# A change to a kernel

A Trainium2 kernel in raw Bass. Each change is traced through the code before it is run; then its result is given, and at the end why.

## The inputs

From the reference program:

~~~python
D_MODEL = 1024
BATCH = 1
SEQ = 256
DEPTH = 1
NSA_WIDTH = D_MODEL // 2
POOL_WIDTH = D_MODEL // 4
SGU_WIDTH = D_MODEL // 4
MIX_WIDTH = NSA_WIDTH + POOL_WIDTH + SGU_WIDTH
NSA_HEADS = 8
NSA_KV_GROUPS = 2
HEADS_PER_GROUP = NSA_HEADS // NSA_KV_GROUPS
HEAD_DIM = NSA_WIDTH // NSA_HEADS
KV_WIDTH = NSA_KV_GROUPS * HEAD_DIM
GATE_WIDTH = NSA_HEADS * 3
CMP_STRIDE = 16
CMP_LEN = 2 * CMP_STRIDE
CMP_HIDDEN = 2 * HEAD_DIM
SEL_BLOCK = 64
SEL_TOPK = 16
N_LOCAL_SEL = 2
SEL_RATIO = SEL_BLOCK // CMP_STRIDE
SEL_AGG = (1.0, 2.0, 2.0, 2.0, 1.0)
FORCE_SCORE = 1e9
WINDOW = 512
Q_BLOCK = 128
REL_BUCKETS = 32
REL_MAX_DIST = 1024
POOL_WINDOWS = (2, 4, 8, 16)
POOL_GROUPS = len(POOL_WINDOWS)
POOL_CH = POOL_WIDTH // POOL_GROUPS
SGU_GROUPS = 4
SGU_CH = SGU_WIDTH // SGU_GROUPS
SGU_CHUNK = 128
IN_WIDTHS = (NSA_WIDTH, KV_WIDTH, KV_WIDTH, KV_WIDTH, KV_WIDTH, KV_WIDTH, KV_WIDTH,
             GATE_WIDTH, POOL_WIDTH, SGU_WIDTH, SGU_WIDTH)
MEM_LEN = 256
def setup_inputs(seed=0):
    out = dict(first_inputs(seed))
    for name, value in second_inputs(seed + 1).items():
        if name != "x":
            out[name + "_2"] = value
    return out
def setup_inputs(seed=0):
    import zlib
    import numpy as np
    out = dict(_drawn_inputs(seed))
    spreads = {}
    factors = {'cmp_b1': 8.0,
     'cmp_b2': 8.0,
     'sgu_norm_b': 8.0,
     'conv_b': 6.864,
     'mlstm_head_norm_w_2': 7.432}
    for name, (base, spread) in spreads.items():
        noise = np.random.default_rng([zlib.crc32(name.encode()), seed]).standard_normal(out[name].shape)
        drawn = base * np.exp(spread * noise) if base else spread * noise
        out[name] = __import__('jax').numpy.asarray(drawn.astype(out[name].dtype))
    for name, factor in factors.items():
        out[name] = (out[name] * factor).astype(out[name].dtype)
    return out
~~~

## The kernel

This version passes the check below. Parts that the changes do not touch are left out, as marked.

~~~python
from contextlib import ExitStack
import concourse.bass as bass
from concourse import mybir
F32 = mybir.dt.float32
F32R = mybir.dt.float32r
ALU = mybir.AluOpType
ACT = mybir.ActivationFunctionType
AX = mybir.AxisListType
P = 128
S = 256
META = 16
T = META + S
D = 1024
KT = D // P
HEADS, GROUPS, HD = 8, 2, 64
NCMP = 15
CSTRIDE = 16
CMP_FIRST = P // CSTRIDE - 1
FFN_TILES = 22
E_TILES = 16
GELU_HEAD = 1
MEM_HEADS = 4
# ... lines 23 to 28 stand in the diff
           ("pool", 2), ("mk", 8), ("sgu_mix", 0), ("pool_mix", 0), ("w_out", 8), ("mv", 4), ("mq", 8), ("mv2", 4),
           ("mo", 8), ("up", 44), ("down", 24), ("conv_in", 64), ("conv_out", 16), ("lgates", 1), ("lk", 8),
           ("lq", 8), ("lv", 16), ("oz", 32), ("lout", 16)]
CHUNK = {}
NCHUNKS = 0
for _name, _n in _LAYOUT:
    CHUNK[_name] = NCHUNKS
    NCHUNKS += _n
_TILES = dict(sgu_v=1, cmp=1, vsw=1, sgu_mix=1, pool_mix=2, mv=2, mv2=2, down=8, conv_out=8, lout=2)
TILE = {}
_t = 0
for _name, _n in _LAYOUT:
    TILE[_name] = _t
# ... lines 42 to 53 left out
NORM_X, NORM_MEM, NORM_MIX, NORM_X1, NORM_MEMOUT, NORM_X2, NORM_FFN, NORM_H0, NORM_H1, NORM_FINAL = range(10)
PRE_X, PRE_H1 = range(2)
RAW_X1, RAW_X2, RAW_H0, RAW_H1 = range(4)
ACT_MEM = 4
ACT_FFN = ACT_MEM + MEM_HEADS
# ... lines 59 to 65 stand in the diff
def span(k, w):
    return slice(k * w, (k + 1) * w) if isinstance(k, int) else bass.ds(k * w, w)
class Chain:
    def __init__(self, eng, sem):
        self.eng, self.sem, self.count = eng, sem, 0
        self.earlier = 0
    def begin_round(self, i, notes):
        self.earlier, self.body_end = notes * i, self.count + notes
    def end_rounds(self, rounds, notes):
        assert self.count == self.body_end
        self.earlier, self.count = 0, self.count + notes * (rounds - 1)
# ... lines 77 to 80 left out
    def wait(self):
        self.eng.wait_ge(self.sem, self.count + self.earlier)
    def link(self, ins):
        self.note(ins)
        self.wait()
def build(nc, weights, x_in, mem_in, meta_in, params, final_gain, rel_bias, onehot, out, bias_rows):
    with ExitStack() as ctx:
        def sb(name, shape, dt=F32):
            return ctx.enter_context(nc.sbuf_tensor(name, shape, dt))
        def sem(name):
            return ctx.enter_context(nc.semaphore(name))
# ... lines 92 to 96 left out
        XR = sb("XR", [P, KT, T])
# ... lines 98 to 101 left out
        AH = sb("AH", [P, E_TILES * T], F32R)
        AL = sb("AL", [P, E_TILES * T], F32R)
        cst = sb("cst", [P, NCOLS])
        ident = sb("ident", [P, P])
        ones_d = sb("ones_d", [P, P])
        ones_h = sb("ones_h", [P, P])
# ... lines 108 to 114 stand in the diff
        rb = sb("rb", [33, HEADS])
        sel = sb("sel", [LHEADS, LHEADS, P])
        small = sb("small", [P, 160])
        AR = sb("AR", [P, 12200])
        def col(name, i=0, w=1):
            return cst[:, COL[name] + i:COL[name] + i + w]
# ... lines 121 to 132 left out
        bias = ar(0, HEADS, S)
# ... lines 134 to 158 left out
        mv = ar(11532, 2, 2)
        rs2 = ar(11536, 2)
        mx4 = ar(11540, 4)
        sm4 = ar(11544, 4)
        rc4 = ar(11548, 4)
        t512 = ar(11552, 512)
        ch = ar(4096, S)
        SS = sb("SS", [P, T])
        final_row = ar(3584, D)
        scaled = ar(0, 2, 512)
        final = ar(1024, 2, D)
        squares = [ar(at, 512) for at in (3072, 4608, 5120, 5632)]
        sqv = SQ[:, :, :].rearrange("p a b -> p (a b)")
# ... lines 172 to 194 left out
        lk = yv.rearrange("p (a b) -> p a b", a=KT)
# ... lines 196 to 218 left out
        acol = small[:, 0:12].rearrange("p (a b) -> p a b", a=3)
        ACC = [psum("acc0", 512), psum("acc1", 512)]
# ... lines 221 to 226 stand in the diff
            sem("rf_zero"), sem("sum_ready"), sem("cmp_hidden"), sem("cmp_copied"), sem("rest_pool"))
        rel_loaded = sem("rel_loaded")
        bias_stored, bias_loaded, out_stored = sem("bias_stored"), sem("bias_loaded"), sem("out_stored")
        weights_loaded = [sem(f"weights_loaded{s}") for s in range(SLOTS)]
        hi_ready, lo_ready, chunk_done = sem("hi_ready"), sem("lo_ready"), sem("chunk_done")
        evacuated = [sem("evacuated0"), sem("evacuated1")]
# ... lines 233 to 238 stand in the diff
        normed, normed_hi, normed_lo = sem("normed"), sem("normed_hi"), sem("normed_lo")
        mem_normed, mem_hi, mem_lo = sem("mem_normed"), sem("mem_hi"), sem("mem_lo")
        rstd_ready = sem("rstd_ready")
# ... lines 242 to 273 left out
        def wait_evacuated(eng, t, i=0):
            eng.wait_ge(evacuated[t % 2], t // 2 + 1 + 2 * i)
        def wait_chunk(eng, n, i=0):
            eng.wait_ge(chunk_done, n + 1 + 4 * i)
        def freed(ins, t):
            ins.then_inc(evacuated[t % 2], 1)
        def wait_y(eng, update):
            eng.wait_ge(y_ready, 7 * update + 7)
            wait_evacuated(eng, TILE[("w_out", "mo", "down")[update]] + KT - 1)
        def a_hi(k, w=S):
            return AH[:, span(k, w)]
# ... lines 285 to 291 stand in the diff
            return lambda k: part[:, (8 + k) * T + lo:(9 + k) * T]
        def l_out(part, k):
            if k < 8:
                return (XH if part is AH else XL)[:, k, 0:S]
# ... lines 296 to 302 left out
        def _(sp):
            sp.dma_start(rb[0:32, :], rel_bias).then_inc(rel_loaded, 16)
            sp.dma_start(hot[0:33, :], onehot).then_inc(rel_loaded, 16)
            for c in range(2):
                sp.dma_start(XR[:, 4 * c:4 * c + 4, META:T], x_in[:, 4 * c:4 * c + 4, :]).then_inc(x_loaded[c], 16)
# ... lines 308 to 330 left out
        def _(pool):
# ... lines 332 to 340 left out
            def sum_pairs(count, lo):
                for k in range(0, KT, 2):
                    pool.wait_ge(sq_ready, 8 * count + k + 2)
                    nc.gpsimd.tensor_tensor(SQ[:, k, lo:T], SQ[:, k, lo:T], SQ[:, k + 1, lo:T], ALU.add).then_inc(pair_summed, 1)
            def rest(pre, lo, h, l):
                for k in range(1, KT, 2):
                    pool.wait_ge(normed_hi, 8 * pre + k + 1)
                    nc.gpsimd.tensor_tensor(l(k), SQ[:, k, lo:T], h(k).bitcast(F32), ALU.subtract).then_inc(rest_pool, 1)
            nc.gpsimd.memset(ones_d[:, :], 1.0 / D).then_inc(consts_ready, 1)
            nc.gpsimd.memset(ones_h[:, :], 1.0 / 512).then_inc(consts_ready, 1)
            nc.gpsimd.memset(ones_1[:, :], 1.0).then_inc(consts_ready, 1)
            chain.link(nc.gpsimd.memset(ident[:, :], 0.0))
            chain.link(nc.gpsimd.memset(sel[:, :, :], 0.0))
            nc.gpsimd.affine_select(out=ident[:, :], in_=ident[:, :], compare_op=ALU.not_equal, fill=1.0, base=0,
# ... lines 355 to 361 stand in the diff
            pool.wait_ge(mem_sq, 1)
            for half in (4, 2, 1):
                ins = nc.gpsimd.tensor_tensor(KTm[:, 0:half, :], KTm[:, 0:half, :], KTm[:, half:2 * half, :], ALU.add)
# ... lines 365 to 373 left out
            nc.gpsimd.affine_select(out=sw, in_=sw, compare_op=ALU.is_ge, fill=0.0, base=0,
                                    pattern=[[0, 4], [1, P]], channel_multiplier=-1).then_inc(sgu_masked, 1)
# ... lines 376 to 412 left out
            with pool.Fori(0, E_TILES) as i:
                pool.wait_ge(c_conv, i + 1)
                nc.gpsimd.tensor_tensor(Yc, Yc, rstd[:, :], ALU.mult).then_inc(c_scaled, 1)
            sum_squares(lambda m: pool.wait_ge(sq_ready, SQ_H1 + m + 1), 0)
            rest(PRE_H1, 0, l_in(AH, 0), l_in(AL, 0))
            def l_mask(h):
                pool.wait_ge(l_decay, 2 * h + 1)
                for s, (keys, first, at) in enumerate(L_KEYS):
                    w = min(keys, S - first) if s else P - META
                    nc.gpsimd.affine_select(out=Dl[0:keys, at:at + w], in_=Dl[0:keys, at:at + w], compare_op=ALU.is_ge, fill=0.0,
                                            base=0 if s else META, pattern=[[1, w]], channel_multiplier=-1).then_inc(l_masked, 1)
            l_mask(0)
            for h in range(LHEADS):
# ... lines 426 to 428 left out
                nc.gpsimd.tensor_tensor(sqh[:, 0:2, :], sqh[:, 0:2, :], sqh[:, 2:4, :], ALU.add).then_inc(l_summed, 1)
# ... lines 430 to 432 left out
        def _(act):
            chain = Chain(act, act_steps)
            def hi(n, i=0):
# ... lines 436 to 438 left out
                nc.scalar.activation(w_hi[:, n % SLOTS, :], raw[:, n % SLOTS, :], ACT.Copy).then_inc(hi_ready, 1)
            def ahead(n, i=0):
                if n + AHEAD < NCHUNKS:
# ... lines 442 to 452 stand in the diff
            def wait_x(update, k):
                act.wait_ge(x_updated, KT // 2 * update + k // 2 + 1)
            def raw_to_hi(lo, u, gain):
                dst = raw_parts(lo)[0]
                for k in range(KT):
                    wait_x(u, k)
                    nc.scalar.activation(dst(k), XR[:, k, lo:T], ACT.Copy, scale=col(gain, k)).then_inc(raw_hi, 1)
            def square_x(lo, update):
                for k in range(0, KT, 2):
                    wait_x(update, k + 1)
                    nc.scalar.activation(SQ[:, k:k + 2, lo:T], XR[:, k:k + 2, lo:T], ACT.Square).then_inc(sq_ready, 2)
            def to_y(t, m, gain, n):
                if m == KT // 2:
                    load_root()
                if m == KT - 1:
                    wait_chunk(act, n)
                    nc.scalar.activation(SQ[:, m, META:T], acc(t)[:, 0:S], ACT.Square).then_inc(last_sq, 1)
                    freed(nc.scalar.activation(Y[:, m, META:T], acc(t)[:, 0:S], ACT.Copy, scale=col(gain, m)), t)
                else:
                    wait_chunk(act, n)
# ... lines 473 to 486 stand in the diff
                to_hi(PRE_X, META, raw_parts(META)[0], k)
            hi(3)
            act.wait_ge(bias_vec, 1)
            nc.scalar.activation(vec[0:HEADS, :], OB[0][0:HEADS, :], ACT.Copy).then_inc(bias_copied, 1)
            n, t = CHUNK["kc"], TILE["kc"]
            wait_chunk(act, n)
            for g in range(GROUPS):
                src = acc(t)[g * HD:(g + 1) * HD, 0:S]
# ... lines 495 to 507 left out
            act.wait_ge(stat_ready, NORM_MEM + 1)
            nc.scalar.activation(root_m[:, 0:S], PTB[:, 0:S], ACT.Sqrt, bias=eps_col).then_inc(root_ready, 1)
# ... lines 510 to 554 left out
            for h in range(HEADS):
# ... lines 556 to 559 left out
                for b in range(4):
                    lo, w = (P * b, P) if b < 2 else (S * (b - 1), S)
# ... lines 562 to 580 left out
                if h == 0:
                    act.wait_ge(mem_normed, 1)
                    nc.scalar.activation(MH[:, :, :], mem_raw, ACT.Copy).then_inc(mem_hi, 1)
                act.wait_ge(turned, h + 1)
                nc.scalar.activation(PTx[:, :, :], PTB[:, :].rearrange("p (b t) -> p b t", b=2)[:, :, 0:384],
                                     ACT.Copy).then_inc(copied, 1)
                fill_act(h)
            for j in range(2):
                wait_evacuated(act, TILE["pool_mix"])
                wait_evacuated(act, TILE["pool_mix"] + 1)
                nc.scalar.activation(a_hi(4 + j), t512[:, j * S:(j + 1) * S], ACT.Copy).then_inc(mix_hi, 1)
            for j in range(2):
                act.wait_ge(sgu_gated, 1)
                nc.scalar.activation(a_hi(6 + j), vg[:, j, :], ACT.Copy).then_inc(mix_hi, 1)
# ... lines 595 to 599 left out
            def v_act(name, q):
                n, t = CHUNK[name] + 2 * q, TILE[name] + q
                wait_chunk(act, n + 1)
                h = q + (2 if name == "mv2" else 0)
# ... lines 604 to 610 stand in the diff
            ahead(CHUNK["mv"] + 2)
# ... lines 612 to 618 stand in the diff
                    act.wait_ge(m_turned, h - 1)
                for b in range(2):
                    last = nc.scalar.activation(Em[:, h % 2, b, :], SC[:, (h % 2) * 512 + b * S:(h % 2) * 512 + (b + 1) * S],
                                                ACT.Exp, bias=small[:, 16 + 2 * h + b:17 + 2 * h + b],
# ... lines 623 to 626 left out
            def m_copy(h):
# ... lines 628 to 630 left out
                nc.scalar.activation(PTm[:, h % 2, :, :], PTB[:, (h % 2) * 512:(h % 2) * 512 + 512].rearrange("p (m t) -> p m t", m=2),
                                     ACT.Copy).then_inc(m_copied, 1)
            def m_hi(h):
                act.wait_ge(m_outs, h + 1)
                nc.scalar.activation(AH[:, 2 * h * S:(2 * h + 2) * S], OB[h % 2][:, :], ACT.Copy).then_inc(act_hi, 1)
# ... lines 636 to 656 left out
            for m in range(KT):
# ... lines 658 to 667 stand in the diff
                    n, t = CHUNK["up"] + 2 * p + v, TILE["up"] + 2 * p + v
                    ahead(n, i)
                    wait_evacuated(act, t, i)
                    nc.scalar.activation((Gt, Vt)[v][:, p % 2, :], Ut[:, v, :], ACT.Identity, bias=taps[:, span(p + 2 * i, 1), 4 * v + 3],
                                         scale=taps[:, span(p + 2 * i, 1), 4 * v + 2]).then_inc(f_init, 1)
# ... lines 673 to 677 left out
            def ffn_hidden(p, i, dst):
                act.wait_ge(act_ready, p + 1 + 2 * i)
                nc.scalar.activation(dst, Ft[:, p % 2, :], ACT.Copy).then_inc(act_hi, 1)
# ... lines 681 to 688 left out
            for m in range(KT):
                n, t = CHUNK["down"] + 3 * m, TILE["down"] + m
# ... lines 691 to 701 stand in the diff
                    ahead(n + c, i)
# ... lines 703 to 706 left out
                nc.scalar.activation(a_hi(i, T), Fc, ACT.Copy).then_inc(act_hi, 1)
            with act.Fori(0, E_TILES) as i:
                conv_act(i)
            for m in range(KT):
                n, t = CHUNK["conv_out"] + 2 * m, TILE["conv_out"] + m
                ahead(n)
                ahead(n + 1)
# ... lines 714 to 720 stand in the diff
                ahead(CHUNK["lk"] + m)
                to_hi(PRE_H1, 0, l_in(AH, 0), m)
            for m in range(KT):
                ahead(CHUNK["lq"] + m)
                if m == 0:
                    wait_evacuated(act, TILE["lgates"])
                    nc.scalar.activation(gx[0:36, :], gx[0:36, :], ACT.Identity, bias=col("gate_b")[0:36]).then_inc(g_raw, 1)
# ... lines 728 to 730 left out
                    nc.scalar.activation(gl[32:36, :], ge[32:36, :], ACT.Ln, bias=ones_1[32:36, 0:1]).then_inc(g_ln, 1)
            def decay(h):
# ... lines 733 to 737 left out
                for s, (keys, first, at) in enumerate(L_KEYS):
                    last = nc.scalar.activation(Dl[0:keys, at:at + S - first], PTB[0:keys, first:S], ACT.Exp,
                                                bias=acol[0:keys, s, h:h + 1])
# ... lines 741 to 784 left out
            def square_half(i):
# ... lines 786 to 789 left out
                src = acc(TILE["lout"] + i)[:, :] if i < 2 else SC[:, span(i - 2, 512)]
# ... lines 791 to 796 left out
            for b in range(2):
                chain.link(square_half(2 + b))
                act.wait_ge(half_based, 1)
                nc.scalar.activation(small[:, 46 + b:47 + b], small[:, 42 + b:43 + b], ACT.Sqrt, bias=small[:, 44 + b:45 + b],
                                     scale=1.0 / D).then_inc(final_root, 1)
            for b in range(2):
                act.wait_ge(final_rstd, b + 1)
# ... lines 804 to 819 stand in the diff
                for _ in range(products):
                    nc.tensor.matmul(SC[:, 0:P], ones_d[:, :], ident[:, :], start=True, stop=True)
            def begin(n, t, first, i=0):
# ... lines 823 to 834 stand in the diff
                    nc.tensor.matmul(acc(t)[:, 0:w], wh, xh(k), start=(k0 == 0 and k == order[0]), stop=False)
                    nc.tensor.matmul(acc(t)[:, 0:w], wh, xl(k), start=False, stop=False)
                    last = nc.tensor.matmul(acc(t)[:, 0:w], wl, xh(k), start=False, stop=(k0 + nk == total and k == order[-1]))
                last.then_inc(chunk_done, 1)
# ... lines 839 to 841 left out
            def pair_tokens(n, t, xh, xl, between=None):
                begin(n + 1, t, True)
# ... lines 844 to 856 stand in the diff
            def xl(k):
                return XL[:, k, META:T]
            def xha(k):
                return XH[:, k, :]
            def xla(k):
# ... lines 862 to 872 stand in the diff
            pair_tokens(CHUNK["vsw"], TILE["vsw"], xh, xl)
            chunk(CHUNK["ks"], TILE["ks"], xh, xl, S)
            chunk(CHUNK["kw"], TILE["kw"], xh, xl, S)
            pe.wait_ge(mem_summed, 1)
            nc.tensor.matmul(PTB[:, 0:S], ones_d[:, :], KTm[:, 0, :], start=True, stop=True).then_inc(stat_ready, 1)
            pe.wait_ge(cmp_in, 2)
            for c in range(2):
# ... lines 880 to 882 left out
                for k in range(KT):
                    j, cols = KT * c + k, slice(k * P, (k + 1) * P)
                    rows = slice(2048 + 64 * j, 2048 + 64 * (j + 1))
# ... lines 886 to 891 left out
            pe.wait_ge(root_ready, 1)
            pe.wait_ge(bias_copied, 1)
            nc.tensor.transpose(OB[1][:, 0:32], ch[0:32, 0:P], ident[0:32, 0:32])
            nc.tensor.transpose(OB[0][:, 0:32], ch[32:64, P:S], ident[32:64, 32:64]).then_inc(cmp_hidden, 1)
# ... lines 896 to 943 left out
            def qk(h):
# ... lines 945 to 951 left out
                for b in range(2):
                    for c in range(2):
                        rows = slice(c * HD, (c + 1) * HD)
# ... lines 955 to 988 left out
            def mem_h(k):
                return MH[:, k, :]
            def mem_l(k):
# ... lines 992 to 1023 left out
            for m in range(KT):
                chunk(CHUNK["w_out"] + m, TILE["w_out"] + m, a_hi, a_lo, S, ready=mix_ready if m == 0 else None,
# ... lines 1026 to 1032 stand in the diff
                for j in (2 * h, 2 * h + 1):
                    wait_evacuated(pe, TILE["mq"] + j)
# ... lines 1035 to 1051 left out
            def m_pv(h):
# ... lines 1053 to 1057 left out
                for v in range(2):
                    for m in range(2):
                        last = nc.tensor.matmul(OB[h % 2][:, v * S:(v + 1) * S], VM[:, 2 * h + v, m, :], PTm[:, h % 2, m, :],
# ... lines 1061 to 1067 stand in the diff
                    m_qk(0)
                if m == 4:
# ... lines 1070 to 1085 left out
            for m in range(KT):
                chunk(CHUNK["mo"] + m, TILE["mo"] + m, a_hi, a_lo, S,
# ... lines 1088 to 1096 stand in the diff
            with pe.Fori(1, FFN_TILES // 2) as i:
                ffn_pe(i)
            for m in range(KT):
                for c in range(3):
                    chunk(CHUNK["down"] + 3 * m + c, TILE["down"] + m, ffn_hi, ffn_lo, S, k0=8 * c,
                          nk=min(8, FFN_TILES - 8 * c), total=FFN_TILES,
# ... lines 1103 to 1111 stand in the diff
            with pe.Fori(1, E_TILES) as i:
                conv_pe(i)
            for m in range(KT):
                for c in range(2):
                    chunk(CHUNK["conv_out"] + 2 * m + c, TILE["conv_out"] + m, lambda k: a_hi(k, T), lambda k: a_lo(k, T), T,
                          k0=8 * c, total=E_TILES, ready=(lambda k: pe.wait_ge(act_lo, ACT_CONV + k + 1)) if m == 0 else None)
# ... lines 1118 to 1124 stand in the diff
                    pe.wait_ge(g_rows, 3)
                    for s, (lo, w) in enumerate(((0, P), (P, P), (2 * P, META))):
                        last = nc.tensor.transpose(OB[0][0:w, 4 * s:4 * s + 4], gA[0:LHEADS, lo:lo + w], ident[0:LHEADS, 0:LHEADS])
                    last.then_inc(g_turned, 1)
            def l_qk(h):
                if h == 0:
                    wait_evacuated(pe, TILE["lk"] + 7)
# ... lines 1132 to 1193 left out
            def rows_product(n, o, x, j, b, last):
                w = n % SLOTS
                hi, lo = (p(j)[:, b * P:(b + 1) * P] for p in x)
# ... lines 1197 to 1222 left out
        def _(dve):
            chain = Chain(dve, vec_steps)
            V = nc.vector
            def lo(n, i=0):
                dve.wait_ge(hi_ready, n + 1 + 4 * i)
                s = n % SLOTS
                V.tensor_tensor(w_lo[:, s, :], raw[:, s, :], w_hi[:, s, :].bitcast(F32), ALU.subtract).then_inc(lo_ready, 1)
# ... lines 1230 to 1242 stand in the diff
                    dve.wait_ge(normed_hi, 8 * pre + k + 1)
                    V.tensor_tensor(l(k), SQ[:, k, a:T], h(k).bitcast(F32), ALU.subtract).then_inc(normed_lo, 1)
            def raw_rest(u, gain, a, k):
                dve.wait_ge(raw_hi, 8 * u + k + 1)
# ... lines 1247 to 1275 stand in the diff
            n, t = CHUNK["vc"], TILE["vc"]
            wait_chunk(dve, n)
            for g in range(GROUPS):
                src = acc(t)[g * HD:(g + 1) * HD, 0:S]
# ... lines 1280 to 1291 left out
            for v in range(2):
                for g in range(GROUPS):
                    src = KC2[:, v, g, :].rearrange("p (c l) -> p l c", l=CSTRIDE)
# ... lines 1295 to 1300 left out
            V.tensor_copy(AH[:, 2048:3072], rf).then_inc(cmp_in, 1)
# ... lines 1302 to 1329 left out
            for g in range(GROUPS):
                rows = slice(g * HD, (g + 1) * HD)
# ... lines 1332 to 1410 left out
            def fill_late(h):
# ... lines 1412 to 1419 left out
                if h == HEADS - 1:
# ... lines 1421 to 1429 left out
                    for r in range(2):
                        t, rows = TILE["pool_mix"] + r, slice(r * HD, (r + 1) * HD)
# ... lines 1432 to 1488 left out
            ahead(CHUNK["mv"])
# ... lines 1490 to 1496 stand in the diff
                                AX.X, ALU.max, negate=True).then_inc(m_max, 1)
# ... lines 1498 to 1529 left out
            m_lo(3)
# ... lines 1531 to 1537 stand in the diff
                    n, t = CHUNK["up"] + 2 * p + v, TILE["up"] + 2 * p + v
                    wait_chunk(dve, n, i)
                    if not first:
# ... lines 1541 to 1547 left out
            def ffn_taps(p, v, i):
                dst = (Gt, Vt)[v][:, p % 2, :]
# ... lines 1550 to 1552 left out
                V.scalar_tensor_tensor(out=dst[:, 2:S], in0=Ut[:, v, 0:S - 2], scalar=taps[:, span(p + 2 * i, 1), 4 * v],
                                       in1=dst[:, 2:S], op0=ALU.mult, op1=ALU.add).then_inc(u_tapped, 1)
# ... lines 1555 to 1562 left out
            ffn_taps(FFN_TILES - 1, 1, 0)
# ... lines 1564 to 1570 stand in the diff
            base_hi = ACT_CONV
            def conv_dve(i):
                n, t = CHUNK["conv_in"], TILE["conv_in"]
# ... lines 1574 to 1582 left out
                V.scalar_tensor_tensor(out=Yc, in0=CX[:, 0:T], scalar=ctaps[:, span(i, 1), 0], in1=Yc, op0=ALU.mult, op1=ALU.add).then_inc(c_conv, 1)
# ... lines 1584 to 1601 left out
            for m in range(KT):
                n, t = CHUNK["conv_out"] + 2 * m, TILE["conv_out"] + m
                ahead(n)
                wait_chunk(dve, n + 1)
# ... lines 1606 to 1625 stand in the diff
                freed(V.tensor_scalar(lq[:, m, :], acc(t)[:, 0:S], S ** -0.5, None, ALU.mult), t)
# ... lines 1627 to 1733 left out
def _pack_weights(np, a):
# ... lines 1735 to 1743 left out
    def deep(w):
        rows = [w[r:r + D] for r in range(0, w.shape[0], D)]
# ... lines 1746 to 1759 left out
    mv = lin(a["w_mv"][0])
    parts += lin(a["w_mk"][0]) + lin(a["w_out"][0]) + pairs_of("mv", mv[0:4]) + lin(a["w_mq"][0]) + pairs_of("mv2", mv[4:8])
    parts += lin(a["w_mo"][0])
    up = a["w_up"][0]
# ... lines 1764 to 1771 left out
    lq, lk, lv, lo, lz, lg = np.split(a["mlstm_in_w_2"][0], [1024, 2048, 4096, 6144, 8192], axis=1)
# ... lines 1773 to 1797 left out
    sb = a["sgu_b"][0]
# ... lines 1799 to 1847 left out
~~~

## The check

Each version is built for the chip and then run in the instruction-level simulator with its race detector on. The run must end, and the outputs must be finite and agree with the reference within bounds. A version can fail by a data race, a semaphore race, a deadlock, NaN or inf, wrong values, a read of memory that it has not written, or a refusal by the build. The simulator fills memory that was never written with NaN and refuses most reads of bytes that still belong to an earlier tile. The race detector takes semaphore waits and drains, with what follows from them, as order. Queue order serves between TensorE's matmuls and transposes, except in the row-tile case below; on another engine it does not order a compute instruction's write after an earlier compute instruction's read, whatever the distance. It also counts as data races, when nothing orders them, two engines on one PSUM bank and 32-partition quadrant, reads included; two matmuls from different row tiles of one tiling mode into one bank and quadrant; and two Pool instructions in which different Q7 cores both read or both write the same 16 partitions, the cores being counted from each operand's start partition. A wait on an engine's compute instruction covers its earlier compute instructions. Most reads of SBUF or PSUM bytes last written under another tensor's name are refused, padding included.

## Change 1, to the kernel above

~~~diff
--- before.py
+++ after.py
@@ -23,6 +23,8 @@
 LHEADS = 4
 EPS = 1e-6
 MASKED = -1.0e30
+STRIPS = 4
+STRIP = P // STRIPS
 SLOTS = 4
 AHEAD = SLOTS - 1
 _LAYOUT = [("kc", 1), ("vc", 1), ("vsw", 2), ("ks", 1), ("kw", 1), ("cmp", 4), ("q", 4), ("gates", 1), ("sgu_v", 2), ("sgu_u", 2),
@@ -59,7 +61,7 @@
 ACT_CONV = ACT_FFN + FFN_TILES
 ACT_LSTM = ACT_CONV + E_TILES
 SQ_H1, SQ_FINAL = 32, 40
-WARM = 28
+WARM, WARM_SPREAD = 7, 20
 WARM_START, WARM_X = 10, 12
 L_KEYS = ((P, 0, 0), (P, P - META, S), (META, S - META, 2 * S - P + META))
 L_PROBS = 2 * S - P + 2 * META
@@ -108,7 +110,7 @@
         ones_1 = sb("ones_1", [P, P])
         Y = sb("Y", [P, KT, T])
         SQ = sb("SQ", [P, KT, T])
-        root = sb("root", [P, T])
+        root = sb("root", [P, T // STRIPS])
         rstd = sb("rstd", [P, T])
         root_m = sb("root_m", [P, T])
         rstd_m = sb("rstd_m", [P, T])
@@ -221,6 +223,9 @@
         SC = psum("scores", 1024)
         PTB = psum("turned", 1024)
         OB = [psum("outs0", 512), psum("outs1", 512)]
+        spread_at = P
+        def spread(w):
+            return OB[1][:, spread_at:spread_at + w]
         x_loaded = [sem("x_loaded0"), sem("x_loaded1")]
         meta_loaded, mem_loaded, params_loaded, gains_loaded = sem("meta_loaded"), sem("mem_loaded"), sem("params_loaded"), sem("gains_loaded")
         rf_zero, sum_ready, cmp_hidden, cmp_copied, rest_pool = (
@@ -233,6 +238,7 @@
         consts_ready = sem("consts_ready")
         sgu_masked = sem("sgu_masked")
         sq_ready, stat_ready, root_ready = sem("sq_ready"), sem("stat_ready"), sem("root_ready")
+        inverted, rstd_spread = sem("inverted"), sem("rstd_spread")
         mem_sq, last_sq, mem_summed, pair_summed, l_summed = sem("mem_sq"), sem("last_sq"), sem("mem_summed"), sem("pair_summed"), sem("l_summed")
         raw_hi, raw_lo, squared_rstd, u_tapped = sem("raw_hi"), sem("raw_lo"), sem("squared_rstd"), sem("u_tapped")
         c_conv, c_scaled = sem("c_conv"), sem("c_scaled")
@@ -285,7 +291,7 @@
         def a_lo(k, w=S):
             return AL[:, span(k, w)]
         def wait_rstd(eng, e):
-            eng.wait_ge(rstd_ready, max(e, 1))
+            eng.wait_ge(rstd_ready, (NORM_X1, NORM_X2, NORM_H0, NORM_H1).index(e) + 1)
         def raw_parts(lo):
             return (lambda k: XH[:, k, lo:T]), (lambda k: XL[:, k, lo:T])
         def l_in(part, lo):
@@ -355,7 +361,7 @@
                                     pattern=[[-1, P]], channel_multiplier=1).then_inc(consts_ready, 1)
             nc.gpsimd.affine_select(out=sel[:, :, :], in_=sel[:, :, :], compare_op=ALU.not_equal, fill=1.0, base=0,
                                     pattern=[[-1, LHEADS], [0, P]], channel_multiplier=1).then_inc(consts_ready, 1)
-            pool.wait_ge(consts_ready, 7)
+            pool.wait_ge(consts_ready, 8)
             nc.gpsimd.memset(AR[:, 2048:3072], 0.0).then_inc(rf_zero, 1)
             sum_pairs(0, META)
             rest(PRE_X, META, *raw_parts(META))
@@ -442,11 +448,15 @@
                     hi(n + AHEAD, i)
             def load_root():
                 nc.scalar.activation(small[:, 157:158], eps_col, ACT.Sqrt)
-            def take_root(e, w, lo, dst=root, loaded=False):
+            def take_root(e, w, loaded=False):
                 if not loaded:
                     load_root()
                 act.wait_ge(stat_ready, e + 1)
-                nc.scalar.activation(dst[:, lo:T], OB[1][:, 0:w], ACT.Sqrt, bias=eps_col).then_inc(root_ready, 1)
+                nc.scalar.activation(root[:, 0:w // STRIPS], OB[1][:, 0:w // STRIPS], ACT.Sqrt, bias=small[:, 159:160],
+                                     scale=1.0 / STRIP ** 2).then_inc(root_ready, 1)
+            def keep_rstd(e, w):
+                act.wait_ge(rstd_spread, max(e, 1))
+                nc.scalar.activation(rstd[:, T - w:T], spread(w), ACT.Copy).then_inc(rstd_ready, 1)
             def to_hi(pre, lo, dst, k):
                 act.wait_ge(normed, 8 * pre + k + 1)
                 nc.scalar.activation(dst(k), SQ[:, k, lo:T], ACT.Copy).then_inc(normed_hi, 1)
@@ -473,14 +483,14 @@
                     nc.scalar.activation(Y[:, m, META:T], acc(t)[:, 0:S], ACT.Copy, scale=col(gain, m)).then_inc(y_ready, 1)
                     freed(nc.scalar.activation(SQ[:, m, META:T], acc(t)[:, 0:S], ACT.Square), t)
             eps_col = small[:, 158:159]
-            act.wait_ge(consts_ready, 7)
+            act.wait_ge(consts_ready, 8)
             nc.scalar.activation(small[:, 156:157], eps_col, ACT.Square)
             for k in range(0, KT, 2):
                 if k % 4 == 0:
                     act.wait_ge(x_loaded[k // 4], 16)
                 nc.scalar.activation(SQ[:, k:k + 2, META:T], XR[:, k:k + 2, META:T], ACT.Square).then_inc(sq_ready, 2)
             hi(0)
-            take_root(NORM_X, S, META)
+            take_root(NORM_X, S)
             hi(1)
             hi(2)
             for k in range(KT):
@@ -604,7 +614,7 @@
                 freed(nc.scalar.activation(VM[:, 2 * h:2 * h + 2, :, :].rearrange("p r b c -> p b r c"),
                                            acc(t)[:, :].rearrange("p (b r c) -> p b r c", b=2, r=2), ACT.Copy), t)
             ahead(CHUNK["mv"])
-            take_root(NORM_MIX, S, META, loaded=True)
+            take_root(NORM_MIX, S, loaded=True)
             ahead(CHUNK["mv"] + 1)
             raw_to_hi(META, RAW_X1, "g_mem_pre")
             v_act("mv", 0)
@@ -612,7 +622,8 @@
             square_x(META, 0)
             v_act("mv", 1)
             ahead(CHUNK["mv"] + 3)
-            take_root(NORM_X1, S, META)
+            take_root(NORM_X1, S)
+            keep_rstd(NORM_X1, S)
             def m_exp(h):
                 act.wait_ge(m_max, h + 1)
                 if h >= 2:
@@ -658,10 +669,11 @@
                 n, t = CHUNK["mo"] + m, TILE["mo"] + m
                 ahead(n)
                 to_y(t, m, "g_mem_post", n)
-            take_root(NORM_MEMOUT, S, META, loaded=True)
+            take_root(NORM_MEMOUT, S, loaded=True)
             raw_to_hi(META, RAW_X2, "g_ffn_pre")
             square_x(META, 1)
-            take_root(NORM_X2, S, META)
+            take_root(NORM_X2, S)
+            keep_rstd(NORM_X2, S)
             taps = col("ffn_conv", 0, 176).rearrange("p (a b) -> p a b", b=8)
             def ffn_act(p, i, hidden):
                 for v in range(2):
@@ -691,11 +703,12 @@
                 for c in range(3):
                     ahead(n + c)
                 to_y(t, m, "g_ffn_post", n + 2)
-            take_root(NORM_FFN, S, META, loaded=True)
+            take_root(NORM_FFN, S, loaded=True)
             act.wait_ge(meta_loaded, 16)
             raw_to_hi(0, RAW_H0, "g_conv")
             square_x(0, 2)
-            take_root(NORM_H0, T, 0)
+            take_root(NORM_H0, T)
+            keep_rstd(NORM_H0, T)
             def conv_act(i):
                 n, t = CHUNK["conv_in"], TILE["conv_in"]
                 for c in range(3):
@@ -714,7 +727,8 @@
                 wait_evacuated(act, t)
                 nc.scalar.activation(XH[:, m, :], XR[:, m, :], ACT.Copy, scale=col("g_mlstm", m)).then_inc(raw_hi, 1)
                 nc.scalar.activation(SQ[:, m, :], XR[:, m, :], ACT.Square).then_inc(sq_ready, 1)
-            take_root(NORM_H1, T, 0)
+            take_root(NORM_H1, T)
+            keep_rstd(NORM_H1, T)
             n, t = CHUNK["lgates"], TILE["lgates"]
             ahead(n)
             for m in range(KT):
@@ -804,16 +818,30 @@
                 nc.scalar.activation(final[:, b, 0:512], scaled[:, b, :], ACT.Copy, scale=small[:, 48 + b:49 + b]).then_inc(final_ready[b], 1)
         @block.tensor
         def _(pe):
+            def sum_strips(src, w, start, stop):
+                w //= STRIPS
+                for r in range(STRIPS):
+                    last = nc.tensor.matmul(OB[1][r * STRIP:(r + 1) * STRIP, 0:w], ones_d[:, 0:STRIP], src[:, r * w:(r + 1) * w],
+                                            start=start, stop=stop)
+                return last
+            def spread_rstd(e, w):
+                pe.wait_ge(inverted, max(e, 1))
+                w //= STRIPS
+                for r in range(STRIPS):
+                    rows = slice(r * STRIP, (r + 1) * STRIP)
+                    last = nc.tensor.matmul(OB[1][:, spread_at + r * w:spread_at + (r + 1) * w], ones_d[rows, :], root[rows, 0:w],
+                                            start=True, stop=True)
+                last.then_inc(rstd_spread, 1)
             def stat_x(e, count, w):
                 for k in range(0, KT, 2):
                     pe.wait_ge(pair_summed, 4 * count + k // 2 + 1)
-                    last = nc.tensor.matmul(OB[1][:, 0:w], ones_d[:, :], SQ[:, k, T - w:T], start=(k == 0), stop=(k == KT - 2))
+                    last = sum_strips(SQ[:, k, T - w:T], w, k == 0, k == KT - 2)
                 last.then_inc(stat_ready, 1)
             def stat_sum(e, count, last_ready, w):
                 pe.wait_ge(sum_ready, count)
-                nc.tensor.matmul(OB[1][:, 0:w], ones_d[:, :], SS[:, T - w:T], start=True, stop=False)
+                sum_strips(SS[:, T - w:T], w, True, False)
                 last_ready()
-                nc.tensor.matmul(OB[1][:, 0:w], ones_d[:, :], SQ[:, KT - 1, T - w:T], start=False, stop=True).then_inc(stat_ready, 1)
+                sum_strips(SQ[:, KT - 1, T - w:T], w, False, True).then_inc(stat_ready, 1)
             def stat_y(e, count):
                 stat_sum(e, count, lambda: pe.wait_ge(last_sq, count), S)
             def keep_warm(products):
@@ -823,12 +851,14 @@
                 pe.wait_ge(lo_ready, n + 1 + 4 * i)
                 if first and t >= 2:
                     pe.wait_ge(evacuated[t % 2], t // 2 + 2 * i)
-            def chunk(n, t, xh, xl, w, i=0, k0=0, nk=KT, total=KT, ready=None, order=None):
+            def chunk(n, t, xh, xl, w, i=0, k0=0, nk=KT, total=KT, ready=None, order=None, between=None):
                 begin(n, t, k0 == 0, i)
                 s = n % SLOTS
                 order = order or range(k0, k0 + nk)
                 for k in order:
                     j = k - k0
+                    if between and j == KT // 2:
+                        between()
                     if ready:
                         ready(k)
                     wh, wl = w_hi[:, s, j * P:(j + 1) * P], w_lo[:, s, j * P:(j + 1) * P]
@@ -844,13 +874,13 @@
                 for b in range(2):
                     o = acc(t)[:, b * S:(b + 1) * S].rearrange("p (r c) -> p r c", r=2)
                     for k in range(KT):
+                        if between and b == 0 and k == KT // 2:
+                            between()
                         cols = slice(k * P, (k + 1) * P)
                         wh, wl = slots(w_hi, n, cols), slots(w_lo, n, cols)
                         nc.tensor.matmul(o, xh(k)[:, b * P:(b + 1) * P], wh, start=(k == 0), stop=False)
                         nc.tensor.matmul(o, xl(k)[:, b * P:(b + 1) * P], wh, start=False, stop=False)
                         last = nc.tensor.matmul(o, xh(k)[:, b * P:(b + 1) * P], wl, start=False, stop=(k == KT - 1))
-                    if b == 0 and between:
-                        between()
                 last.then_inc(chunk_done, 2)
             def xh(k):
                 return XH[:, k, META:T]
@@ -862,11 +892,13 @@
                 return XL[:, k, :]
             def pre_ready(pre):
                 return lambda k: pe.wait_ge((normed_lo, rest_pool)[k % 2], 4 * pre + k // 2 + 1)
-            pe.wait_ge(consts_ready, 7)
+            pe.wait_ge(consts_ready, 8)
             keep_warm(WARM_START)
             stat_x(NORM_X, 0, S)
             pe.wait_ge(rel_loaded, 32)
             nc.tensor.matmul(OB[0][0:HEADS, :], rb[:, :], hot[0:33, :], start=True, stop=True).then_inc(bias_vec, 1)
+            keep_warm(WARM_X)
+            spread_rstd(NORM_X, S)
             keep_warm(WARM_X)
             chunk(CHUNK["kc"], TILE["kc"], xh, xl, S, ready=pre_ready(PRE_X))
             chunk(CHUNK["vc"], TILE["vc"], xh, xl, S)
@@ -1026,7 +1058,7 @@
                       order=(0, 1, 2, 4, 5, 6, 7, 3) if m == 0 else None)
             stat_y(NORM_MIX, 1)
             for q in range(2):
-                pair_tokens(CHUNK["mv"] + 2 * q, TILE["mv"] + q, mem_h, mem_l)
+                pair_tokens(CHUNK["mv"] + 2 * q, TILE["mv"] + q, mem_h, mem_l, (lambda: spread_rstd(NORM_MIX, S)) if q == 0 else None)
             def raw_ready(u):
                 return lambda k: pe.wait_ge(raw_lo, 8 * u + k + 1)
             def m_qk(h):
@@ -1061,7 +1093,8 @@
                                                 start=(m == 0), stop=(m == 1))
                 last.then_inc(m_outs, 1)
             for m in range(KT):
-                chunk(CHUNK["mq"] + m, TILE["mq"] + m, xh, xl, S, ready=raw_ready(RAW_X1) if m == 0 else None)
+                chunk(CHUNK["mq"] + m, TILE["mq"] + m, xh, xl, S, ready=raw_ready(RAW_X1) if m == 0 else None,
+                      between=(lambda: spread_rstd(NORM_X1, S)) if m == 1 else None)
                 if m == 0:
                     stat_x(NORM_X1, 1, S)
                 if m == 2:
@@ -1088,9 +1121,12 @@
                       ready=(lambda k: pe.wait_ge(act_lo, ACT_MEM + k // 2 + 1)) if m == 0 else None)
             stat_y(NORM_MEMOUT, 2)
             keep_warm(WARM)
+            spread_rstd(NORM_MEMOUT, S)
+            keep_warm(WARM_SPREAD)
             def ffn_pe(i, first=False):
                 for r in range(4):
-                    chunk(CHUNK["up"] + r, TILE["up"] + r, xh, xl, S, i=i, ready=raw_ready(RAW_X2) if first and r == 0 else None)
+                    chunk(CHUNK["up"] + r, TILE["up"] + r, xh, xl, S, i=i, ready=raw_ready(RAW_X2) if first and r == 0 else None,
+                          between=(lambda: spread_rstd(NORM_X2, S)) if first and r == 1 else None)
                     if first and r == 0:
                         stat_x(NORM_X2, 2, S)
             ffn_pe(0, True)
@@ -1103,9 +1139,12 @@
                           ready=(lambda k: pe.wait_ge(act_lo, ACT_FFN + k + 1)) if m == 0 else None)
             stat_y(NORM_FFN, 3)
             keep_warm(WARM)
+            spread_rstd(NORM_FFN, S)
+            keep_warm(WARM_SPREAD)
             def conv_pe(i, first=False):
                 for r in range(4):
-                    chunk(CHUNK["conv_in"] + r, TILE["conv_in"] + r, xha, xla, T, i=i, ready=raw_ready(RAW_H0) if first and r == 0 else None)
+                    chunk(CHUNK["conv_in"] + r, TILE["conv_in"] + r, xha, xla, T, i=i, ready=raw_ready(RAW_H0) if first and r == 0 else None,
+                          between=(lambda: spread_rstd(NORM_H0, T)) if first and r == 1 else None)
                     if first and r == 0:
                         stat_x(NORM_H0, 3, T)
             conv_pe(0, True)
@@ -1118,7 +1157,7 @@
             chunk(CHUNK["lgates"], TILE["lgates"], xha, xla, T, ready=raw_ready(RAW_H1))
             stat_sum(NORM_H1, 4, lambda: pe.wait_ge(sq_ready, SQ_H1 + KT), T)
             for m in range(KT):
-                chunk(CHUNK["lk"] + m, TILE["lk"] + m, xha, xla, T)
+                chunk(CHUNK["lk"] + m, TILE["lk"] + m, xha, xla, T, between=(lambda: spread_rstd(NORM_H1, T)) if m == 0 else None)
             for m in range(KT):
                 chunk(CHUNK["lq"] + m, TILE["lq"] + m, l_in(AH, META), l_in(AL, META), S, ready=pre_ready(PRE_H1) if m == 0 else None)
                 if m == 5:
@@ -1230,13 +1269,14 @@
             def ahead(n, i=0):
                 if n + AHEAD < NCHUNKS:
                     lo(n + AHEAD, i)
-            def reciprocal_root(e, a):
+            def invert_root(e, w):
                 dve.wait_ge(root_ready, e + 1)
-                V.reciprocal(rstd[:, a:T], root[:, a:T]).then_inc(rstd_ready, 1)
-                wait_rstd(dve, e)
-            def apply_norm(pre, gain, a, h, l, k):
+                V.reciprocal(root[:, 0:w // STRIPS], root[:, 0:w // STRIPS]).then_inc(inverted, 1)
+            def wait_spread(e):
+                dve.wait_ge(rstd_spread, max(e, 1))
+            def apply_norm(pre, gain, a, r, h, l, k):
                 if k < KT:
-                    V.scalar_tensor_tensor(out=SQ[:, k, a:T], in0=XR[:, k, a:T], scalar=col(gain, k), in1=rstd[:, a:T],
+                    V.scalar_tensor_tensor(out=SQ[:, k, a:T], in0=XR[:, k, a:T], scalar=col(gain, k), in1=r,
                                            op0=ALU.mult, op1=ALU.mult).then_inc(normed, 1)
                 k -= 2
                 if k >= 0 and k % 2 == 0:
@@ -1247,29 +1287,42 @@
                 V.scalar_tensor_tensor(out=XL[:, k, a:T], in0=XR[:, k, a:T], scalar=col(gain, k),
                                        in1=XH[:, k, a:T].bitcast(F32), op0=ALU.mult, op1=ALU.subtract).then_inc(raw_lo, 1)
             def post_norm(e, update, gain, a, between=None):
-                reciprocal_root(e, META)
+                invert_root(e, S)
                 wait_y(dve, update)
+                wait_spread(e)
                 scaled = chain.count
-                for k in range(0, KT, 2):
+                def scale(k):
                     chain.note(V.tensor_tensor(Y[:, k:k + 2, META:T], Y[:, k:k + 2, META:T],
-                                               rstd[:, META:T].unsqueeze(1).to_broadcast([P, 2, S]), ALU.mult))
-                    if k:
-                        add(k - 2, update, scaled)
-                add(KT - 2, update, scaled)
+                                               spread(S).unsqueeze(1).to_broadcast([P, 2, S]), ALU.mult))
+                def rest(k):
+                    raw_rest(update, gain, a, k)
+                    raw_rest(update, gain, a, k + 1)
+                scale(0)
+                scale(2)
+                add(0, update, scaled)
+                scale(4)
+                add(2, update, scaled)
+                rest(0)
+                scale(6)
+                add(4, update, scaled)
+                rest(2)
+                add(6, update, scaled)
                 if between:
                     between()
-                for k in range(KT):
-                    raw_rest(update, gain, a, k)
+                rest(4)
+                rest(6)
             def add(k, update, scaled):
                 dve.wait_ge(vec_steps, scaled + k // 2 + 1)
                 V.tensor_tensor(XR[:, k:k + 2, META:T], XR[:, k:k + 2, META:T], Y[:, k:k + 2, META:T], ALU.add).then_inc(x_updated, 1)
             V.memset(rb[32:33, :], MASKED).then_inc(consts_ready, 1)
             V.memset(small[:, 158:159], EPS).then_inc(consts_ready, 1)
+            V.memset(small[:, 159:160], EPS / STRIP ** 2).then_inc(consts_ready, 1)
             lo(0)
             dve.wait_ge(gains_loaded, 16)
-            reciprocal_root(NORM_X, META)
+            invert_root(NORM_X, S)
+            wait_spread(NORM_X)
             for k in range(KT + 1):
-                apply_norm(PRE_X, "g_mix_pre", META, *raw_parts(META), k)
+                apply_norm(PRE_X, "g_mix_pre", META, spread(S), *raw_parts(META), k)
             lo(1)
             lo(2)
             ahead(CHUNK["kc"])
@@ -1490,7 +1543,8 @@
             post_norm(NORM_MIX, 0, "g_mem_pre", META, lambda: ahead(CHUNK["mv"] + 1))
             for c in range(2, 4):
                 ahead(CHUNK["mv"] + c)
-            reciprocal_root(NORM_X1, META)
+            invert_root(NORM_X1, S)
+            wait_rstd(dve, NORM_X1)
             def m_maximum(h):
                 dve.wait_ge(m_scores, h + 1)
                 V.tensor_reduce(small[:, 16 + 2 * h:18 + 2 * h], SC[:, (h % 2) * 512:(h % 2) * 512 + 512].rearrange("p (b m) -> p b m", b=2),
@@ -1531,7 +1585,8 @@
             for m in range(KT):
                 ahead(CHUNK["mo"] + m)
             post_norm(NORM_MEMOUT, 1, "g_ffn_pre", META)
-            reciprocal_root(NORM_X2, META)
+            invert_root(NORM_X2, S)
+            wait_rstd(dve, NORM_X2)
             taps = col("ffn_conv", 0, 176).rearrange("p (a b) -> p a b", b=8)
             def ffn_dve(p, i, first=False):
                 for v in range(2):
@@ -1564,7 +1619,8 @@
             for c in range(24):
                 ahead(CHUNK["down"] + c)
             post_norm(NORM_FFN, 2, "g_conv", 0)
-            reciprocal_root(NORM_H0, 0)
+            invert_root(NORM_H0, T)
+            wait_rstd(dve, NORM_H0)
             V.tensor_tensor(rstd2, rstd[:, :], rstd[:, :], ALU.mult).then_inc(squared_rstd, 1)
             ctaps = col("conv_taps", 0, 48).rearrange("p (a b) -> p a b", b=3)
             chain.link(V.memset(CX[:, 0:2], 0.0))
@@ -1606,20 +1662,21 @@
                 freed(V.tensor_tensor(XR[:, m, :], acc(t)[:, 0:T], XR[:, m, :], ALU.add), t)
                 ahead(n + 1)
                 raw_rest(RAW_H1, "g_mlstm", 0, m)
-            reciprocal_root(NORM_H1, 0)
+            invert_root(NORM_H1, T)
+            wait_rstd(dve, NORM_H1)
             def lk_tiles(first, end):
                 for m in range(first, end):
                     n, t = CHUNK["lk"] + m, TILE["lk"] + m
                     wait_chunk(dve, n)
                     freed(V.tensor_tensor(lk[:, m, :], acc(t)[:, 0:T], rstd[:, :], ALU.mult), t)
-                    apply_norm(PRE_H1, "g_mlstm", 0, l_in(AH, 0), l_in(AL, 0), m)
+                    apply_norm(PRE_H1, "g_mlstm", 0, rstd[:, :], l_in(AH, 0), l_in(AL, 0), m)
                     ahead(n)
             n, t = CHUNK["lgates"], TILE["lgates"]
             wait_chunk(dve, n)
             freed(V.tensor_tensor(gx[0:36, :], acc(t)[0:36, 0:T], rstd[0:36, :], ALU.mult), t)
             ahead(n)
             lk_tiles(0, KT)
-            apply_norm(PRE_H1, "g_mlstm", 0, l_in(AH, 0), l_in(AL, 0), KT)
+            apply_norm(PRE_H1, "g_mlstm", 0, rstd[:, :], l_in(AH, 0), l_in(AL, 0), KT)
             for m in range(KT):
                 n, t = CHUNK["lq"] + m, TILE["lq"] + m
                 wait_chunk(dve, n)
~~~

### Trace

1. The hunks, in order.
- Constants: `STRIPS = 4`, `STRIP = 32`; `WARM, WARM_SPREAD = 7, 20`.
- `root` shrinks to `[P, T // STRIPS]` = [128, 68].
- `spread(w)` is `OB[1][:, 128:128+w]`; `OB[1]` is a PSUM tensor of 512 columns.
- New semaphores `inverted`, `rstd_spread`; `wait_rstd` counts only X1, X2, H0, H1.
- `consts_ready` waits go from 7 to 8 on Pool, ACT and PE; DVE adds a memset of `small[:, 159:160]`.
- ACT: `take_root` reads `OB[1][:, 0:w//4]` into `root`; `keep_rstd` copies `spread(w)` into `rstd`, after X1, X2, H0, H1.
- PE: `sum_strips` and `spread_rstd` are new; `stat_x` and `stat_sum` use `sum_strips`; `chunk` gains `between`; the `between` of `pair_tokens` moves to `b == 0, k == 4`; eight calls of `spread_rstd`.
- DVE: `invert_root` inverts `root` in place; `wait_spread`; `apply_norm` takes `r`; `post_norm` reads `spread(S)` and interleaves `scale`, `add`, `rest`.

2. `consts_ready`. Pool increments five times (`ones_d`, `ones_h`, `ones_1`, two `affine_select`), DVE twice before the change: 7. The new memset makes 8, which matches the three waits.

3. Shapes. `OB[1]` holds 512 fp32 per partition, 2 KiB, one bank. For w = S the strip width is 64, for w = T it is 68. The sums occupy columns 0:68 at most; the spread occupies 128:384 or 128:400. Both fit, they are disjoint in columns, and they share that single bank.

4. `sum_strips`. For r = 0, 1, 3 with w = 64: outputs `OB[1][0:32, 0:64]`, `[32:64, 0:64]`, `[96:128, 0:64]`; stationary `ones_d[:, 0:32]`, moving `src[:, 0:64]`, `[:, 64:128]`, `[:, 192:256]`. Both operands start at partition 0 with 128 rows, so these are column tiles. Do four groups with `start=True` in one bank clear each other's bits? The Trainium skill, PSUM — Partial Sum Buffer, states that a first matmul clears bits over its bank only on the quadrants it writes, and that column tiles may share a bank on disjoint partitions. Each strip owns one quadrant, so the accumulation over k = 0, 2, 4, 6 is sound.

5. Values. Quadrant r of `OB[1]` holds the mean square m of tokens r·w to (r+1)·w. `take_root` gives sqrt(m/1024 + EPS/1024) = sqrt(m + EPS)/32, since `STRIP ** 2` = 1024. The reciprocal is 32/sqrt(m + EPS). The spread sums 32 rows times 1/1024: 32 · 32/1024 = 1, giving 1/sqrt(m + EPS). The column order r·w + j matches the token order. The arithmetic is right.

6. `inverted` and `rstd_spread`. `invert_root` runs for X, MIX, X1, MEMOUT, X2, FFN, H0, H1, reaching 1 to 8. `max(e, 1)` with e = 0, 2, 3, 4, 5, 6, 7, 8 gives 1, 2, 3, 4, 5, 6, 7, 8. `spread_rstd` is called in the same order, so `rstd_spread` matches as well. `keep_rstd` increments `rstd_ready` four times and `wait_rstd` asks for 1 to 4. Other users of `rstd_ready` in the left-out lines cannot be checked.

7. `spread_rstd(NORM_X, S)`, the first call, after `pe.wait_ge(inverted, 1)`. The matmul is `nc.tensor.matmul(OB[1][:, spread_at + r * w:spread_at + (r + 1) * w], ones_d[rows, :], root[rows, 0:w], start=True, stop=True)`.
- r = 0: operands on partitions 0:32, output `OB[1][:, 128:192]`.
- r = 1: operands on 32:64, output `[:, 192:256]`.
- r = 2: operands on 64:96, output `[:, 256:320]`.
- r = 3: operands on 96:128, output `[:, 320:384]`.
The Trainium skill, TensorE: Matmul & The Clock Gate, states that the row tile position follows the start partition of the two SBUF operands. So the four matmuls are row tiles (0,0), (32,0), (64,0), (96,0), each K = 32, M = 128, all in one tiling mode. Each output spans all 128 partitions, hence all four quadrants of the one bank of `OB[1]`.

8. Does anything order these four matmuls? The only wait stands before the loop, and only `last` carries an increment; between r = 0 and r = 1 there is no wait and no drain. The Trainium skill, PSUM — Partial Sum Buffer, states that different row tiles cannot access one bank at the same time, that software must synchronise them, and that two such writes into one bank and quadrant raise the collision error. The check withholds queue order across row tiles and counts this pair as a data race. Disjoint columns do not help, since the unit is bank and quadrant. The passing code's own row-tiled transposes, `ch[0:32, ...]` and `ch[32:64, ...]`, go to `OB[1]` and `OB[0]`, two different banks. The conflict here lies in program order alone and occurs on every schedule.

9. Is step 7 reached? PE needs `consts_ready` 8, `pair_summed` 1 to 4, `rel_loaded` 32, then `inverted` 1. ACT runs `hi(0)`, then `take_root` on `stat_ready` 1. DVE runs `lo(0)` on `hi_ready` 1, waits for `gains_loaded`, then `invert_root` on `root_ready` 1. None of these waits on anything after the spread, so no cycle forms. `root[:, 0:64]` is written on all 128 partitions by ACT before DVE reads it, and `small[:, 159:160]` is covered by the wait for 8. ACT's read of `OB[1]` is ordered before the spread through `root_ready` and `inverted`.

10. Operand legality. `apply_norm` takes `in1=spread(S)` from PSUM with `XR` and the scalar in SBUF: one PSUM tensor input. `scale` has one PSUM input as well. The in-place reciprocal overlaps its operand fully. `keep_rstd` reads PSUM on ACT, which is allowed. Operand starts at 0, 32, 64, 96 are the permitted tile positions. The printed lines give no ground for a refusal by the build.

11. Later accesses to `OB[1]`. DVE's reads of the first spread end with `normed` 8; `to_hi`, `rest_pool` and `pre_ready` carry that to PE before the transpose into `OB[1][:, 0:32]`. In `post_norm(NORM_MIX)` the last `scale(6)` is awaited by `add(6)` on `vec_steps`, and `raw_lo` 8 follows, which chunk `mq` 0 waits for before `stat_x(NORM_X1)`. `keep_rstd(NORM_X1)` precedes `m_exp` on ACT; the waits of `m_pv` are left out. All of these come after the first spread in any case.

12. Later deadlock. `spread_rstd(NORM_MIX)` sits inside pair `mv` 0, which needs `lo` of chunk `mv`+1; that was issued three chunks ahead. `spread_rstd(NORM_H1)` sits in `lk` 0, whose `begin` waits for the evacuation of tile `lk`−2, the last `conv_out` tile, freed before `invert_root(NORM_H1)`. The printed waits resolve.

13. Weighing. Counts, shapes and values hold up, and no earlier fault appears in the printed lines. The fault of steps 7 and 8 is certain and is met at the first norm: four row-tiled matmuls write one bank and quadrant of `OB[1]` with no wait between them. The forecast is a failure by a data race, a PSUM bank conflict between row tiles, in `spread_rstd(NORM_X, S)`.

Verdict before the run: it fails with a data race (chance of passing: 4 in 100).

### Result

The version failed with a data race.

~~~text
PsumBankConflict: PSUM bank conflict (core 0): PE WRITE(outs1) and the earlier PE WRITE(outs1) both use PSUM bank 7, partitions 0-31, and nothing orders them: the earlier instruction is PE instruction #40 and engine PE is only synchronized with PE instructions through #26. PSUM collision: two Tensor Engine matmuls from different row tiles (stationary operands at SBUF partitions 0 and 32, tiling mode 32x128) write the same PSUM bank quadrant (partitions 0-127 and 0-127) without ordering. The PE array runs different row tiles of one tiling mode concurrently; on trn2 this is NRT error 1004 (PSUM_COLLISION) at 4 or more fp32 columns per matmul and silently wrong sums at 1-2 columns.
Prior Instruction I-1918 :  PE Matmult wait:S[inverted]>=1 out=[dt.float32@outs1_set+128:[[512, 128], [1, 64]]] in=[dt.float32@root_set:[[68, 32], [1, 64]], dt.float32@ones_d_set:[[128, 32], [1, 128]]] start_tensor_calc=True stop_tensor_calc=True tile_size=(32, 128) tile_position=(0, 0) 
Current Instruction I-1919 :  PE Matmult out=[dt.float32@outs1_set+192:[[512, 128], [1, 64]]] in=[dt.float32@root_set+2176:[[68, 32], [1, 64]], dt.float32@ones_d_set+4096:[[128, 32], [1, 128]]] start_tensor_calc=True stop_tensor_calc=True tile_size=(32, 128) tile_position=(32, 0) 
~~~

## Trying a fix

Steps 7 and 8 already found this fault: I-1918 and I-1919 are the r = 0 and r = 1 matmuls of `spread_rstd(NORM_X, S)`, row tiles (0, 0) and (32, 0) in mode 32x128, both writing `OB[1]`, bank 7, unordered. Each next strip needs a completion wait.

~~~diff
--- before.py
+++ after.py
@@ -239,5 +239,5 @@
         sgu_masked = sem("sgu_masked")
         sq_ready, stat_ready, root_ready = sem("sq_ready"), sem("stat_ready"), sem("root_ready")
-        inverted, rstd_spread = sem("inverted"), sem("rstd_spread")
+        inverted, rstd_spread, strip_spread = sem("inverted"), sem("rstd_spread"), sem("strip_spread")
         mem_sq, last_sq, mem_summed, pair_summed, l_summed = sem("mem_sq"), sem("last_sq"), sem("mem_summed"), sem("pair_summed"), sem("l_summed")
         raw_hi, raw_lo, squared_rstd, u_tapped = sem("raw_hi"), sem("raw_lo"), sem("squared_rstd"), sem("u_tapped")
@@ -832,4 +832,7 @@
                     last = nc.tensor.matmul(OB[1][:, spread_at + r * w:spread_at + (r + 1) * w], ones_d[rows, :], root[rows, 0:w],
                                             start=True, stop=True)
+                    if r < STRIPS - 1:
+                        last.then_inc(strip_spread, 1)
+                        pe.wait_ge(strip_spread, (STRIPS - 1) * (max(e, 1) - 1) + r + 1)
                 last.then_inc(rstd_spread, 1)
             def stat_x(e, count, w):
~~~

Each of the first three strips now completes before PE issues the next, in all eight calls; the waits ask for 1 to 24 in order. Only PE raises and awaits `strip_spread`, so no cycle or semaphore race arises, and `rstd_spread` keeps its counts. The new risks are one more semaphore and a later fault that the first one hid, probably around another use of `OB[1]` in left-out lines. The printed waits look sound, so a pass is likelier than not. Chance of passing: 82 in 100.

The patched version passed the check.

The run confirms that the three waits per call of `spread_rstd` close the conflict, that the check finds no second fault behind it, and that the counts up to 24 hold; it was not run on a chip. The patch cures the fault: every strip but the last completes before the next is issued. It gives up the overlap of the four row tiles and takes one more semaphore. The printed lines show no other place to mend.

## Why change 1 failed

The rule comes from the Trainium skill, PSUM — Partial Sum Buffer: different row tiles must not write one bank and quadrant at once, and software has to order them. Each matmul here writes at least 64 fp32 columns, so by the message a run on a chip would raise the error too (not run). Before the change, each matmul of `stat_x` and `stat_sum` took all 128 rows of `ones_d[:, :]` from partition 0, so they ran on the whole array, where queue order serves.

The trace in hindsight. The forecast was right. Steps 7 and 8 decided it, and they hold. The first result settles that the build accepted the kernel and that the first spread was reached, as steps 9 and 10 expected. Steps 6, 11 and 12 rested partly on left-out lines; the patched version keeps those waits and calls, and it passed the check. It also keeps the scaled arithmetic of step 5, whose outputs agreed with the reference within the bounds. The trace named no second fault, and the run of the patched version showed none.

To carry over. When a loop slices both SBUF operands of a matmul at partitions 0, 32, 64 and 96, the matmuls are different row tiles; check that their outputs fall in different banks or quadrants or have a wait or an explicit drain between them, since disjoint columns of one bank do not separate them.
